# A change to a kernel

A Trainium2 kernel in Tile. Each change is traced through the code before it is run; then its result is given, and at the end why.

## The reference

~~~python
import jax, jax.numpy as jnp
from jax import lax
import numpy as np
D_MODEL = 1024
BATCH = 1
SEQ = 2048
DEPTH = 1
DEC_BATCH = 8
DEC_SEQ = 1
PAST_LEN = 512
PAGE_SIZE = 128
D_MIX = D_MODEL
D_ATT = D_MIX // 2
D_CHK = D_MIX - D_ATT
HEAD_DIM = 64
N_HEADS = D_ATT // HEAD_DIM
CHUNK = 128
CH_GROUP = 128
N_GROUPS = D_CHK // CH_GROUP
Q_BLOCK = 128
EPS = 1e-6
SCALE = HEAD_DIM ** -0.5
SPLIT_IDX = (D_ATT, 2 * D_ATT, 3 * D_ATT, 3 * D_ATT + N_HEADS, 4 * D_ATT + N_HEADS,
             4 * D_ATT + N_HEADS + D_CHK, 4 * D_ATT + N_HEADS + 2 * D_CHK)
D_IN = 4 * D_ATT + N_HEADS + 3 * D_CHK
kernel_name = 'hymba_fox_chunk_gmlp_decode_step'
def rms_norm(x, g):
    xf = x.astype(jnp.float32)
    y = xf * lax.rsqrt(jnp.mean(xf * xf, axis=-1, keepdims=True) + EPS)
    return (y * g.astype(jnp.float32)).astype(x.dtype)
def branch_inputs(x, g_norm, w_in, b_f, g_q, g_k, g_v):
    B, S, _ = x.shape
    h = rms_norm(x, g_norm)
    p = h @ w_in
    q, k, v, fz, za, u, gv, zc = jnp.split(p, SPLIT_IDX, axis=-1)
    q = rms_norm(q.reshape(B, S, N_HEADS, HEAD_DIM), g_q)
    k = rms_norm(k.reshape(B, S, N_HEADS, HEAD_DIM), g_k)
    v = v.reshape(B, S, N_HEADS, HEAD_DIM)
    logf = jax.nn.log_sigmoid((fz + b_f).astype(jnp.float32))
    u = u.reshape(B, S, N_GROUPS, CH_GROUP)
    gv = rms_norm(gv.reshape(B, S, N_GROUPS, CH_GROUP), g_v.reshape(N_GROUPS, CH_GROUP))
    return q, k, v, logf, za, u, gv, zc
def fox_prompt(q, k, v, logf):
    f32 = jnp.float32
    B, S, H, Dh = q.shape
    c = jnp.cumsum(logf, axis=1).transpose(0, 2, 1)
    kf = k.astype(f32)
    vf = v.astype(f32)
    qf = q.astype(f32)
    pos_k = jnp.arange(S)
    def block(i):
        start = i * Q_BLOCK
        qb = lax.dynamic_slice_in_dim(qf, start, Q_BLOCK, axis=1)
        cb = lax.dynamic_slice_in_dim(c, start, Q_BLOCK, axis=2)
        s = jnp.einsum('bqhd,bkhd->bhqk', qb, kf) * SCALE
        s = s + cb[:, :, :, None] - c[:, :, None, :]
        pos_q = start + jnp.arange(Q_BLOCK)
        s = jnp.where(pos_k[None, :] <= pos_q[:, None], s, -jnp.inf)
        pr = jax.nn.softmax(s, axis=-1)
        return jnp.einsum('bhqk,bkhd->bqhd', pr, vf)
    o = lax.map(block, jnp.arange(S // Q_BLOCK))
    return o.transpose(1, 0, 2, 3, 4).reshape(B, S, H, Dh)
def fox_sample(q, k, v, logf, k_past, v_past, logf_past):
    f32 = jnp.float32
    P = k_past.shape[1]
    T = q.shape[1]
    kk = jnp.concatenate([k_past.astype(f32), k.astype(f32)], axis=1)
    vv = jnp.concatenate([v_past.astype(f32), v.astype(f32)], axis=1)
    c = jnp.cumsum(jnp.concatenate([logf_past.astype(f32), logf], axis=1), axis=1).transpose(0, 2, 1)
    s = jnp.einsum('bqhd,bkhd->bhqk', q.astype(f32), kk) * SCALE
    s = s + c[:, :, P:, None] - c[:, :, None, :]
    mask = jnp.arange(P + T)[None, :] <= (P + jnp.arange(T))[:, None]
    s = jnp.where(mask, s, -jnp.inf)
    pr = jax.nn.softmax(s, axis=-1)
    return jnp.einsum('bhqk,bkhd->bqhd', pr, vv)
def chunk_mix(gv, w_s, b_s):
    B, S, G, C = gv.shape
    n = -(-S // CHUNK)
    vp = jnp.pad(gv, ((0, 0), (0, n * CHUNK - S), (0, 0), (0, 0))).reshape(B, n, CHUNK, G, C)
    w = w_s * jnp.tril(jnp.ones((CHUNK, CHUNK), w_s.dtype))
    s = jnp.einsum('gts,bnsgc->bntgc', w, vp) + b_s.T[None, None, :, :, None]
    return s.reshape(B, n * CHUNK, G, C)[:, :S]
def merge(x, attn, za, mix, u, zc, w_out):
    B, S, _ = x.shape
    a = attn.astype(x.dtype).reshape(B, S, D_ATT) * jax.nn.silu(za)
    m = (u * mix.astype(x.dtype)).reshape(B, S, D_CHK) * jax.nn.silu(zc)
    return x + jnp.concatenate([a, m], axis=-1) @ w_out
def setup_inputs(seed: int = 0) -> dict:
    key = jax.random.key(seed)
    ks = jax.random.split(key, 16)
    f32 = jnp.float32
    n_pages = PAST_LEN // PAGE_SIZE
    n_used = DEC_BATCH * n_pages
    n_phys = n_used + (n_used + 3) // 4
    nrm = jax.random.normal
    x_prompt = nrm(ks[0], (BATCH, SEQ, D_MODEL), f32)
    x_sample = nrm(ks[1], (DEC_BATCH, DEC_SEQ, D_MODEL), f32)
    cache_k = nrm(ks[2], (DEPTH, n_phys, PAGE_SIZE, N_HEADS, HEAD_DIM), f32)
    cache_v = nrm(ks[3], (DEPTH, n_phys, PAGE_SIZE, N_HEADS, HEAD_DIM), f32)
    cache_logf = jax.nn.log_sigmoid(3.0 + nrm(ks[4], (DEPTH, n_phys, PAGE_SIZE, N_HEADS), f32))
    page_table = jax.random.permutation(ks[5], n_phys)[:n_used].reshape(DEC_BATCH, n_pages).astype(jnp.int32)
    g_norm = 1.0 + 0.02 * nrm(ks[6], (DEPTH, D_MODEL), f32)
    w_in = nrm(ks[7], (DEPTH, D_MODEL, D_IN), f32) * D_MODEL ** -0.5
    b_f = 3.0 + 0.5 * nrm(ks[8], (DEPTH, N_HEADS), f32)
    g_q = 1.0 + 0.02 * nrm(ks[9], (DEPTH, HEAD_DIM), f32)
    g_k = 1.0 + 0.02 * nrm(ks[10], (DEPTH, HEAD_DIM), f32)
    g_v = 1.0 + 0.02 * nrm(ks[11], (DEPTH, D_CHK), f32)
    w_s = nrm(ks[12], (DEPTH, N_GROUPS, CHUNK, CHUNK), f32) * CHUNK ** -0.5
    b_s = 1.0 + 0.1 * nrm(ks[13], (DEPTH, N_GROUPS, CHUNK), f32)
    w_out = nrm(ks[14], (DEPTH, D_MIX, D_MODEL), f32) * D_MIX ** -0.5
    return {'x_prompt': x_prompt, 'x_sample': x_sample, 'cache_k': cache_k, 'cache_v': cache_v,
            'cache_logf': cache_logf, 'page_table': page_table, 'g_norm': g_norm, 'w_in': w_in,
            'b_f': b_f, 'g_q': g_q, 'g_k': g_k, 'g_v': g_v, 'w_s': w_s, 'b_s': b_s, 'w_out': w_out}
def reference(x_prompt, x_sample, cache_k, cache_v, cache_logf, page_table, g_norm, w_in,
              b_f, g_q, g_k, g_v, w_s, b_s, w_out):
    DB = x_sample.shape[0]
    P = page_table.shape[1] * PAGE_SIZE
    xp, xs = x_prompt, x_sample
    kp_l, vp_l, lp_l, ks_l, vs_l, ls_l, gs_l = [], [], [], [], [], [], []
    for l in range(DEPTH):
        q, k, v, logf, za, u, gv, zc = branch_inputs(xp, g_norm[l], w_in[l], b_f[l], g_q[l], g_k[l], g_v[l])
        attn = fox_prompt(q, k, v, logf)
        mix = chunk_mix(gv, w_s[l], b_s[l])
        xp = merge(xp, attn, za, mix, u, zc, w_out[l])
        kp_l.append(k); vp_l.append(v); lp_l.append(logf)
        q2, k2, v2, logf2, za2, u2, gv2, zc2 = branch_inputs(xs, g_norm[l], w_in[l], b_f[l], g_q[l], g_k[l], g_v[l])
        k_past = cache_k[l][page_table].reshape(DB, P, N_HEADS, HEAD_DIM)
        v_past = cache_v[l][page_table].reshape(DB, P, N_HEADS, HEAD_DIM)
        logf_past = cache_logf[l][page_table].reshape(DB, P, N_HEADS)
        attn2 = fox_sample(q2, k2, v2, logf2, k_past, v_past, logf_past)
        mix2 = chunk_mix(gv2, w_s[l], b_s[l])
        xs = merge(xs, attn2, za2, mix2, u2, zc2, w_out[l])
        ks_l.append(k2); vs_l.append(v2); ls_l.append(logf2); gs_l.append(gv2)
    k_prompt = jnp.stack(kp_l); v_prompt = jnp.stack(vp_l); logf_prompt = jnp.stack(lp_l)
    k_sample = jnp.stack(ks_l); v_sample = jnp.stack(vs_l); logf_sample = jnp.stack(ls_l)
    gv_sample = jnp.stack(gs_l)
    return (xp, xs, k_prompt, v_prompt, logf_prompt, k_sample, v_sample, logf_sample, gv_sample)
_drawn_inputs = setup_inputs
def setup_inputs(seed=0):
    import zlib
    import numpy as np
    out = dict(_drawn_inputs(seed))
    spreads = {}
    factors = {'cache_logf': 3.08, 'g_norm': 2.721, 'g_q': 25.047, 'g_v': 7.463}
    for name, (base, spread) in spreads.items():
        noise = np.random.default_rng([zlib.crc32(name.encode()), seed]).standard_normal(out[name].shape)
        drawn = base * np.exp(spread * noise) if base else spread * noise
        out[name] = __import__('jax').numpy.asarray(drawn.astype(out[name].dtype))
    for name, factor in factors.items():
        out[name] = (out[name] * factor).astype(out[name].dtype)
    return out
~~~

## The kernel

This version passes the check below. Parts that the changes do not touch are left out, as marked.

~~~python
from contextlib import ExitStack
import concourse.bass as bass
import concourse.tile as tile
from concourse import bass_utils, mybir
from concourse.masks import make_identity
from concourse._compat import with_exitstack
F32 = mybir.dt.float32
F32R = mybir.dt.float32r
BF16 = mybir.dt.bfloat16
I32 = mybir.dt.int32
AF = mybir.ActivationFunctionType
ALU = mybir.AluOpType
AX = mybir.AxisListType
PSUM = bass.MemoryType.PSUM
DRAM = bass.MemoryType.DRAM
P = 128
SEQ = 2048
D = 1024
KT = D // P
NT = SEQ // P
NH = 8
HD = 64
NG = 4
EPS = 1e-6
SCALE = HD ** -0.5
BIG = 1e30
DB = 8
NPG = 4
D_IN = 3592
OQ, OK, OV, OF = 0, 512, 1024, 1536
OZA, OU, OGV, OZC = 1544, 2056, 2568, 3080
NCP = 2
FILL = 0.85
LAG = 4600.0
AVLAG = 3
WK = 10
FGAP = 3000.0
NSC = 3
NTP = 2
NAV = 2
KB0 = (0, 4, 12, 24)
QCS = (0, 1, 2, 3)
POOLSUM = (1, 3)
MLEAD = 1.5
MOFF = 0.2
DEC = 7
@with_exitstack
def hymba_step(ctx, tc, x_prompt, x_sample, cache_k, cache_v, cache_logf, page_table, g_norm, w_in,
               b_f, g_q, g_k, g_v, w_s, b_s, w_out,
               y_prompt, y_sample, k_prompt, v_prompt, logf_prompt,
               k_sample, v_sample, logf_sample, gv_sample):
    nc = tc.nc
    n_phys = cache_k.shape[1]
    x = x_prompt[0]
    xs = x_sample.rearrange("b s d -> (b s) d")
    w = w_in[0]
    wo = w_out[0]
    y = y_prompt[0]
    ys = y_sample.rearrange("b s d -> (b s) d")
    k_out = k_prompt[0, 0].rearrange("s h d -> s (h d)")
    v_out = v_prompt[0, 0].rearrange("s h d -> s (h d)")
    lf_out = logf_prompt[0, 0]
    ks_out = k_sample[0].rearrange("b s h d -> (b s) (h d)")
    vs_out = v_sample[0].rearrange("b s h d -> (b s) (h d)")
    lfs_out = logf_sample[0].rearrange("b s h -> (b s) h")
    gvs_out = gv_sample[0].rearrange("b s g c -> (b s) (g c)")
    ck = cache_k[0].rearrange("n p h d -> n p (h d)")
    cv = cache_v[0].rearrange("n p h d -> n p (h d)")
    clf = cache_logf[0]
    const = ctx.enter_context(tc.tile_pool(name="const", bufs=1))
    big = ctx.enter_context(tc.tile_pool(name="big", bufs=16))
    med = ctx.enter_context(tc.tile_pool(name="med", bufs=11))
    wk = ctx.enter_context(tc.tile_pool(name="wk", bufs=WK))
    sm = ctx.enter_context(tc.tile_pool(name="sm", bufs=12))
    dr = ctx.enter_context(tc.tile_pool(name="dr", bufs=1, space=DRAM))
    cnt = [0]
    def tname(t):
        cnt[0] += 1
        return f"{t}_{cnt[0]}"
    def s8(dt=F32, t="s8"):
        return big.tile([P, 2048], dt, tag="s8", name=tname(t))
    def s4(dt=F32, t="s4"):
        return med.tile([P, D], dt, tag="s4", name=tname(t))
    def raw2():
        return med.tile([P, 512], F32, tag="raw", bufs=3, name=tname("raw"))
    def s2(dt=F32, t="s2"):
        return wk.tile([P, 512], dt, tag="t2", name=tname(t))
    def small(n):
        return sm.tile([P, 8], F32, tag="sm", name=tname("sm"))[:, :n]
    pool_of = {}
    def bank(tag, n=512):
        pool, bufs = pool_of[tag]
        return pool.tile([P, n], F32, tag=tag, bufs=bufs, name=tname(tag))
    class Pe:
        clock = 0.0
        waiting = []
    def pe(ns):
        Pe.clock += ns
    def later(ns, fn):
        Pe.waiting.append((Pe.clock + ns, len(Pe.waiting), fn))
    def pump(all_=False):
        while Pe.waiting and (all_ or Pe.waiting[0][0] <= Pe.clock):
            Pe.waiting.pop(0)[2]()
    def mm(out, lhsT, rhs, start, stop, ns):
        nc.tensor.matmul(out, lhsT, rhs, start=start, stop=stop)
        pe(ns)
    def transpose(out, in_, idn):
        nc.tensor.transpose(out, in_, idn)
        pe(109)
    ctx.enter_context(tc.manual_schedule(engines={mybir.EngineType.PE}))
    ident = const.tile([P, P], F32, name="ident")
    make_identity(nc, ident)
    identb = const.tile([P, P], BF16, name="identb")
    nc.vector.tensor_copy(identb, ident)
    maskf = s2(t="maskf")[:, :P]
    nc.gpsimd.memset(maskf, 0.0)
    nc.gpsimd.affine_select(maskf, maskf, pattern=[[-1, P]], compare_op=ALU.is_ge, fill=BIG,
                            base=0, channel_multiplier=1)
    maskb = const.tile([P, 2, P], BF16, name="maskb")
    nc.vector.tensor_copy(maskb[:, 0], maskf)
    maskg = s2(t="maskg")[:, :P]
    nc.gpsimd.memset(maskg, 0.0)
    nc.gpsimd.affine_select(maskg, maskg, pattern=[[1, P]], compare_op=ALU.is_ge, fill=BIG,
                            base=0, channel_multiplier=-1)
    nc.vector.tensor_copy(maskb[:, 1], maskg)
    mhalf = const.tile([P, 8], F32, name="mhalf")
    nc.gpsimd.memset(mhalf, -0.5)
    zero1 = const.tile([P, 1], F32, name="zero1")
    nc.gpsimd.memset(zero1, 0.0)
    pt_sb = const.tile([1, DB * NPG], I32, name="pt_sb")
    nc.gpsimd.dma_start(pt_sb, page_table.rearrange("b n -> (b n)").unsqueeze(0))
    gT = const.tile([P, KT], F32, name="gT")
    nc.scalar.dma_start(gT, g_norm[0].rearrange("(k p) -> p k", p=P), allow_slow_non_contiguous=True)
    gqk = const.tile([P, 2, HD], F32, name="gqk")
    nc.gpsimd.dma_start(gqk[:, 0], g_q[0].partition_broadcast(P))
    nc.gpsimd.dma_start(gqk[:, 1], g_k[0].partition_broadcast(P))
    nc.vector.tensor_scalar(gqk[:, 0], gqk[:, 0], -SCALE, None, op0=ALU.mult)
    bfb = const.tile([P, NH], F32, name="bfb")
    nc.gpsimd.dma_start(bfb, b_f[0].partition_broadcast(P))
    gvT = const.tile([P, NG], F32, name="gvT")
    nc.gpsimd.dma_start(gvT, g_v[0].rearrange("(g c) -> c g", g=NG), allow_slow_non_contiguous=True)
    bsb = const.tile([P, NG, P], F32, name="bsb")
    nc.gpsimd.dma_start(bsb.rearrange("p g t -> p (g t)"),
                        b_s[0].rearrange("g t -> (g t)").partition_broadcast(P))
    w00 = const.tile([DB, NG], F32, name="w00")
    nc.gpsimd.dma_start(w00, w_s[0][:, 0, 0].partition_broadcast(DB), allow_slow_non_contiguous=True)
    fz_all = const.tile([P, NT, NH], F32, name="fz_all")
    last = const.tile([NH, 4], F32, name="last")
    kbias = const.tile([P, NH, 40], F32, name="kbias")
    qref = const.tile([P, NH, 4], F32, name="qref")
    wst = s4(F32R, "wst").rearrange("s (g t) -> s g t", g=NG)
    hTs = const.tile([P, KT, 40], F32R, name="hTs")
    qk_hi = dr.tile([2 * 512, SEQ], F32, name="qk_hi")
    qk_lo = dr.tile([2 * 512, SEQ], F32, name="qk_lo")
    v_st = dr.tile([SEQ, NH, P], F32, name="v_st")
    mixT = dr.tile([512, SEQ], F32, name="mixT")
    mT = dr.tile([512, SEQ], F32, name="mT")
    zT = dr.tile([512, SEQ], F32, name="zT")
    aT = dr.tile([2, 512, SEQ], F32, name="aT")
    cT = dr.tile([NH, SEQ], F32, name="cT")
    rT = dr.tile([NH, SEQ], F32, name="rT")
    p_s = dr.tile([DB, D_IN], F32, name="p_s")
    q_s = dr.tile([DB, 512], F32, name="q_s")
    ones_d = dr.tile([2, SEQ], F32, name="ones_d")
    mrow = dr.tile([NH, 2, SEQ], F32, name="mrow")
    lastd = dr.tile([NH, 4], F32, name="lastd")
    tiny = dr.tile([3, DB, NH], F32, name="tiny")
    def rstd_of(ss, n, rows, inv_n):
        r = small(n)[:rows]
        nc.gpsimd.tensor_scalar(r, ss, inv_n, EPS, op0=ALU.mult, op1=ALU.add)
        nc.gpsimd.tensor_tensor(r, r, mhalf[:rows, :n], op=ALU.pow)
        return r
    def split(hi, lo, src, eng):
        if eng == "act":
            nc.scalar.copy(hi, src)
        else:
            nc.gpsimd.tensor_scalar(hi, src, 1.0, 0.0, op0=ALU.mult, op1=ALU.add)
        nc.vector.tensor_tensor(lo, src, hi.bitcast(F32), op=ALU.subtract)
    def split_weights(hi, lo, src, g, eng):
        if eng == "act":
            nc.scalar.activation(hi, src, AF.Copy, scale=g)
        else:
            nc.gpsimd.tensor_scalar(hi, src, g, 0.0, op0=ALU.mult, op1=ALU.add)
        nc.vector.scalar_tensor_tensor(lo, src, g, hi.bitcast(F32), op0=ALU.mult, op1=ALU.subtract)
    def log_sigmoid(out, z, rows, n):
        a, b, c, e = (s2(t="lsig")[:rows, :n] for _ in range(4))
        nc.vector.tensor_scalar(a, z, -1.0, None, op0=ALU.mult)
        nc.vector.tensor_tensor(a, a, z, op=ALU.min)
        nc.scalar.activation(e, a, AF.Exp, bias=zero1[:rows])
        nc.vector.tensor_scalar(b, e, 2.0, None, op0=ALU.add)
        nc.vector.reciprocal(b, b)
        nc.vector.tensor_tensor(b, b, e, op=ALU.mult)
        nc.vector.tensor_tensor(a, b, b, op=ALU.mult)
        nc.vector.tensor_scalar(c, a, 1.0 / 17.0, None, op0=ALU.mult)
        for k in range(15, 1, -2):
            nc.vector.scalar_tensor_tensor(c, c, 1.0 / k, a, op0=ALU.add, op1=ALU.mult)
        nc.vector.tensor_scalar(b, b, 2.0, None, op0=ALU.mult)
        nc.vector.scalar_tensor_tensor(c, c, 1.0, b, op0=ALU.add, op1=ALU.mult)
        nc.vector.scalar_tensor_tensor(out, z, 0.0, c, op0=ALU.min, op1=ALU.subtract)
    def load_unit(segs, raws=None):
        n = sum(m for _, m in segs)
        out = []
        for k in range(KT):
# ... lines 204 to 210 left out
            split_weights(hi[:, k % 2], lo[:, k % 2], raw, gT[:, k:k + 1], "pool" if k % 2 else "act")
            out.append((hi[:, k % 2], lo[:, k % 2]))
        return out
    hT = []
    def norm_tile(xa, xv, rows=P):
        nc.sync.dma_start(xv, xa)
        junk = wk.tile([P, D], BF16, tag="t2", name=tname("junk"))[:rows]
        ss = small(1)[:rows]
        nc.scalar.activation(junk, xv, AF.Square, bias=zero1[:rows], accum_out=ss)
        r = rstd_of(ss, 1, rows, 1.0 / D)
        nc.vector.tensor_scalar(xv, xv, r, None, op0=ALU.mult)
        return xv
    xpair = {}
    def norm_prompt(i):
        if i < NT - 2:
            if i % 2 == 0:
                xpair[i // 2] = s8(t="xp")
            xv = xpair[i // 2][:, (i % 2) * D:(i % 2 + 1) * D]
        else:
            xv = s4(t="xt")
        return norm_tile(x[i * P:(i + 1) * P], xv)
    def turn_tile(i, hv):
        c, j = i // 2, i % 2
        if j == 0:
            hT.append(tuple(s8(F32R, t).rearrange("p (k t) -> p k t", k=KT) for t in ("hh", "hl")))
        hi, lo = hT[c]
        for b in range(2):
            pt = bank("tp")
            for k in range(4):
                kk = 4 * b + k
                transpose(pt[:, k * P:(k + 1) * P], hv[:, kk * P:(kk + 1) * P], ident)
            p3 = pt.rearrange("p (k t) -> p k t", k=4)
            sl = (slice(None), slice(4 * b, 4 * b + 4), slice(j * P, (j + 1) * P))
            split(hi[sl], lo[sl], p3, "act")
    def turn_sample(hv):
        pt = bank("tp")
        for k in range(KT):
            transpose(pt[:, k * DB:(k + 1) * DB], hv[:, k * P:(k + 1) * P], ident[:DB, :DB])
        p3 = pt[:, :KT * DB].rearrange("p (k t) -> p k t", k=KT)
        nc.vector.memset(hTs.bitcast(F32), 0.0)
        split(hTs[:, :, 0:DB], hTs[:, :, 32:32 + DB], p3, "act")
    def tok_products(unit, n, i):
        hi, lo = hT[i // 2]
        t = slice((i % 2) * P, (i % 2 + 1) * P)
        po = bank("acc")
        for k in range(KT):
            wh, wl = unit[k]
            mm(po[:, :n], hi[:, k, t], wh, k == 0, False, n * 0.422)
            mm(po[:, :n], hi[:, k, t], wl, False, False, n * 0.422)
            mm(po[:, :n], lo[:, k, t], wh, False, k == KT - 1, n * 0.422)
            pump()
        return po
    def sample_products(unit, n, segs):
        po = bank("acc")
        for k in range(KT):
            wh, wl = unit[k]
# ... lines 267 to 276 left out
    def normed(src, n, width, rows=P):
        sq = s2(t="sq")[:rows, :n * width]
        nc.scalar.activation(sq, src, AF.Square, bias=zero1[:rows])
        ss = small(n)[:rows]
        nc.vector.tensor_reduce(ss, sq.rearrange("p (n d) -> p n d", n=n), axis=AX.X, op=ALU.add)
        r = rstd_of(ss, n, rows, 1.0 / width)
        o = s2(t="nrm")[:rows]
        ov = o[:, :n * width].rearrange("p (n d) -> p n d", n=n)
        nc.vector.tensor_tensor(ov, src.rearrange("p (n d) -> p n d", n=n),
                                r.unsqueeze(2).to_broadcast([rows, n, width]), op=ALU.mult)
        return o, ov
    def mul_g(ov, a, b, gap, width, rows=P):
        nc.vector.tensor_tensor(ov[:, a:b], ov[:, a:b], gap.unsqueeze(1).to_broadcast([rows, b - a, width]),
                                op=ALU.mult)
    def qkv_tile(u, unit, i):
        po = tok_products(unit, 392 if u == 3 else 384, i)
        t0 = i * P
        hs = list(range(6 * u, 6 * u + 6))
        nq = len([h for h in hs if h < 8])
        nk = len([h for h in hs if 8 <= h < 16])
        nv = len([h for h in hs if h >= 16])
        m = nq + nk
        if m:
# ... lines 300 to 308 left out
            def turn():
                pt = bank("tp")
                for j in range(m // 2):
                    transpose(pt[:, j * P:(j + 1) * P], o[:, j * P:(j + 1) * P], ident)
                hi, lo = s2(F32R, "qkh")[:, :cols], s2(F32R, "qkl")[:, :cols]
                split(hi, lo, pt[:, :cols], "act")
                for src, dst in ((hi, qk_hi), (lo, qk_lo)):
                    nc.sync.dma_start(dst[f0:f0 + cols, t0:t0 + P].rearrange("(j p) t -> p j t", p=P),
                                      src.rearrange("p (j t) -> p j t", t=P).bitcast(F32))
            later(LAG, turn)
        if nv:
            c0 = m * HD
# ... lines 321 to 332 left out
    def gv_tile(unit, i):
        po = tok_products(unit, 512, i)
        o, ov = normed(po, NG, P)
        hi, lo = s2(F32R, "gvh"), s2(F32R, "gvl")
        split(hi, lo, o, "pool")
        def mix():
            mx = s2(t="mx")
            mx3 = mx.rearrange("c (g t) -> c g t", g=NG)
            for b in range(2):
                pm = bank("pm").rearrange("c (g t) -> c g t", g=2)
                for g2 in range(2):
                    g = 2 * b + g2
# ... lines 345 to 352 left out
            nc.sync.dma_start(mixT[:, i * P:(i + 1) * P].rearrange("(g c) t -> c g t", c=P), mx3)
        later(LAG, mix)
    def feat_steps(po, unit, f0, cp):
        for cc in range(2):
            hi, lo = hT[2 * cp + cc]
            pv = po[:, cc * 256:(cc + 1) * 256]
            for k in range(KT):
                wh, wl = unit[k]
                a, b = wh[:, f0:f0 + P], wl[:, f0:f0 + P]
                mm(pv, a, hi[:, k], k == 0, False, 109)
                mm(pv, a, lo[:, k], False, False, 109)
                mm(pv, b, hi[:, k], False, k == KT - 1, 109)
                yield 327
    def run_steps(g):
        for _ in g:
            pump()
    def twice_silu(po):
        th, sz = s2(t="th"), s2(t="sz")
        nc.scalar.activation(th, po, AF.Tanh, bias=zero1, scale=0.5)
        nc.vector.scalar_tensor_tensor(sz, th, 1.0, po, op0=ALU.add, op1=ALU.mult)
        return sz
    def cols_of(t, f, cp):
        return t[f * P:(f + 1) * P, cp * 512:(cp + 1) * 512]
    def u_steps(unit, f0, f, cp, tag):
        mx = s2(t="mxu")
        nc.sync.dma_start(mx, cols_of(mixT, f, cp))
        po = bank(tag)
        yield from feat_steps(po, unit, f0, cp)
        nc.vector.scalar_tensor_tensor(mx, mx, 0.5, po, op0=ALU.mult, op1=ALU.mult)
        return mx
    def zc_steps(unit, f0, f, cp, tag, mx):
        po = bank(tag)
        yield from feat_steps(po, unit, f0, cp)
        sz = twice_silu(po)
        nc.gpsimd.tensor_tensor(mx, mx, sz, op=ALU.mult)
        nc.sync.dma_start(cols_of(mT, f, cp), mx)
    def za_steps(unit, f0, f, cp, tag):
        po = bank(tag)
        yield from feat_steps(po, unit, f0, cp)
        nc.sync.dma_start(cols_of(zT, f, cp), twice_silu(po))
    def uz_steps(uu, fu, uc, fc, f, cp, tag):
        mx = yield from u_steps(uu, fu, f, cp, tag)
        yield from zc_steps(uc, fc, f, cp, tag, mx)
    def gates():
# ... lines 397 to 406 left out
        def turn():
            for b in range(4):
                pt = bank("tp")
                for j in range(4):
                    transpose(pt[:NH, j * P:(j + 1) * P], lf3[:, 4 * b + j], ident)
                lT, cs = s2(t="lT")[:NH], s2(t="cs")[:NH]
                nc.scalar.copy(lT, pt[:NH])
# ... lines 414 to 416 left out
                nc.sync.dma_start(cT[:, b * 512:(b + 1) * 512], cs)
                css.append(cs)
            later(8000, turn_back)
        def turn_back():
            nc.sync.dma_start(lastd, last)
            nc.vector.memset(qref, 0.0)
            nc.sync.dma_start(qref[:, :, 1:4], lastd[:, 0:3].partition_broadcast(P),
                              allow_slow_non_contiguous=True)
            pt = bank("tp")
            for n in range(NT):
                transpose(pt[:, n * NH:(n + 1) * NH], css[n // 4][:, (n % 4) * P:(n % 4 + 1) * P], ident[:NH, :NH])
            cK = pt[:, :NT * NH].rearrange("p (n h) -> p h n", h=NH)
            for c in range(4):
                o, n = KB0[c], 4 * c + 4
                nc.vector.tensor_tensor(kbias[:, :, o:o + n], qref[:, :, c:c + 1].to_broadcast([P, NH, n]),
                                        cK[:, :, :n], op=ALU.subtract)
        later(8000, turn)
    B = DB
    BH = DB * NH
    am_s = dr.tile([B, D], F32, name="am_s")
    z_s = dr.tile([B, 512], F32, name="z_s")
    o_s = dr.tile([B, 512], F32, name="o_s")
    def silu2(z):
        th = s2(t="th")[:B]
        nc.scalar.activation(th, z, AF.Tanh, bias=zero1[:B], scale=0.5)
        nc.vector.scalar_tensor_tensor(th, th, 1.0, z, op0=ALU.add, op1=ALU.mult)
        return th
    def from_ps(o, n=512):
        t = s2(t="ps")[:B, :n]
        nc.sync.dma_start(t, p_s[:, o:o + n])
        return t
# ... lines 448 to 462 left out
    def decode_qk():
        nc.sync.dma_start(vs_out, p_s[:, OV:OV + 512])
        qk = []
        for (gi, o) in ((0, OQ), (1, OK)):
            t, ov = normed(from_ps(o), NH, HD, rows=B)
            mul_g(ov, 0, NH, gqk[:B, gi], HD, rows=B)
            qk.append(t)
        qn, kn = qk
        nc.sync.dma_start(ks_out, kn)
# ... lines 472 to 474 left out
        sself = small(NH)[:B]
        nc.vector.tensor_reduce(sself, t.rearrange("p (n d) -> p n d", n=NH), axis=AX.X, op=ALU.add)
        nc.sync.dma_start(tiny[1], sself)
        fz2 = from_ps(OF, NH)
# ... lines 479 to 482 left out
        nc.sync.dma_start(tiny[0], lf2)
    dmas = [None, None]
    def page_loads(b, half, jobs):
        prev = dmas.pop(0)
        for g in range(2):
            at = pt_sb[0:1, b * NPG + 2 * half + g:b * NPG + 2 * half + g + 1]
            with (tc.issue_after(prev.ins) if prev is not None else ExitStack()):
                reg = nc.sync.value_load(at, min_val=0, max_val=n_phys - 1)
            for src, dst in jobs:
                ins = nc.sync.dma_start(dst(g), src[bass.ds(reg, 1)].rearrange("o p f -> (o p) f"))
        dmas.append(ins)
    def decode_attention():
        keep = s4(t="keep")
        lfp, sc, prT = (keep[:, i * NPG * BH:(i + 1) * NPG * BH].rearrange("p (n m) -> p n m", n=NPG)
                        for i in range(3))
        for b in range(B):
            qb = s2(t="qb")
            nc.sync.dma_start(qb, q_s[b].partition_broadcast(P))
            for half in range(2):
                kb = s4(t="kb")
                page_loads(b, half, [(ck, lambda g: kb[:, g * 512:(g + 1) * 512]),
                                     (clf, lambda g: lfp[:, 2 * half + g, b * NH:(b + 1) * NH])])
                k3 = kb.rearrange("p (g f) -> p g f", g=2)
                nc.gpsimd.tensor_tensor(k3, k3, qb.unsqueeze(1).to_broadcast([P, 2, 512]), op=ALU.mult)
                nc.vector.tensor_reduce(sc[:, 2 * half:2 * half + 2, b * NH:(b + 1) * NH],
                                        kb.rearrange("p (g n d) -> p g n d", g=2, n=NH), axis=AX.X, op=ALU.add)
                yield
        yield
        run_av(0)
        one, lfT, cc = (s2(t=t)[:BH] for t in ("one", "lfT", "cc"))
        nc.vector.memset(one, 1.0)
        pt = bank("tp")
        for g in range(NPG):
            transpose(pt[:BH, g * P:(g + 1) * P], lfp[:, g], ident)
        nc.scalar.copy(lfT, pt[:BH])
        nc.vector.tensor_tensor_scan(cc, one, lfT, 0.0, op0=ALU.mult, op1=ALU.add)
        pt = bank("tp")
        for g in range(NPG):
            transpose(pt[:BH, g * P:(g + 1) * P], sc[:, g], ident)
        lg = s2(t="lg")[:BH]
        nc.vector.tensor_tensor(lg, cc, pt[:BH], op=ALU.add)
# ... lines 524 to 527 left out
        nc.vector.tensor_tensor(own[:, 0:1], own[:, 0:1], cc[:, 511:512], op=ALU.add)
        nc.vector.tensor_reduce(own[:, 2:3], lg, axis=AX.X, op=ALU.min)
        nc.vector.tensor_tensor(own[:, 2:3], own[:, 2:3], own[:, 0:1], op=ALU.min)
        nc.scalar.activation(lg, lg, AF.Exp, bias=own[:, 2:3], scale=-1.0, accum_out=own[:, 3:4])
        nc.scalar.activation(own[:, 4:5], own[:, 0:1], AF.Exp, bias=own[:, 2:3], scale=-1.0)
        nc.vector.tensor_tensor(own[:, 5:6], own[:, 3:4], own[:, 4:5], op=ALU.add)
        nc.vector.reciprocal(own[:, 6:7], own[:, 5:6])
        nc.vector.tensor_scalar(lg, lg, own[:, 6:7], None, op0=ALU.mult)
        nc.vector.tensor_tensor(own[:, 7:8], own[:, 4:5], own[:, 6:7], op=ALU.mult)
        nc.sync.dma_start(tiny[2].rearrange("b (h o) -> (b h) o", o=1), own[:, 7:8])
        yield
        yield
        run_av(0)
        pt = bank("tp")
        for g in range(NPG):
            transpose(pt[:, g * BH:(g + 1) * BH], lg[:, g * P:(g + 1) * P], ident[:BH, :BH])
        nc.scalar.copy(prT, pt[:, :NPG * BH].rearrange("p (n m) -> p n m", n=NPG))
        onef, oner = keep[:, 768:776], const.tile([P, 8], F32R, name="oner")
# ... lines 546 to 548 left out
        for b in range(B):
            vbs = []
            for half in range(2):
                vb = s4(t="vb")
                page_loads(b, half, [(cv, lambda g: vb[:, g * 512:(g + 1) * 512])])
                v4 = vb.rearrange("p (g n d) -> p g n d", g=2, n=NH)
                pr = prT[:, 2 * half:2 * half + 2, b * NH:(b + 1) * NH]
                nc.gpsimd.tensor_tensor(v4, v4, pr.unsqueeze(3).to_broadcast([P, 2, NH, HD]), op=ALU.mult)
                nc.gpsimd.tensor_tensor(vb[:, :512], vb[:, :512], vb[:, 512:], op=ALU.add)
                vbs.append(vb[:, :512])
                yield
            nc.gpsimd.tensor_tensor(vbs[0], vbs[0], vbs[1], op=ALU.add)
            hi, lo = s2(F32R, "vh"), s2(F32R, "vl")
            split(hi, lo, vbs[0], "pool")
            def summed(b=b, hi=hi, lo=lo):
                po = bank("tp")
                mm(po[:8], oner, hi, True, False, 216)
                mm(po[:8], oner, lo, False, True, 216)
                t = s2(t="ob")[:1]
                nc.scalar.copy(t, po[:1])
                nc.sync.dma_start(o_s[b:b + 1], t)
            later(8000, summed)
    def decode_out():
        am = s4(t="am")[:B]
# ... lines 573 to 585 left out
    def out_sample(am):
        pt = bank("tp")
        for k in range(KT):
            transpose(pt[:, k * B:(k + 1) * B], am[:, k * P:(k + 1) * P], ident[:B, :B])
        p3 = pt[:, :KT * B].rearrange("p (k t) -> p k t", k=KT)
        amT = s2(F32R, "amTs")[:, :KT * 40].rearrange("p (k t) -> p k t", k=KT)
# ... lines 592 to 596 left out
        for f in range(2):
            po = bank("acc")
            for k in range(KT):
                wh, wl = (t[:, f * 512:(f + 1) * 512] for t in wo_hl[k])
# ... lines 601 to 608 left out
    SEGS = [[(0, 384)], [(384, 384)], [(768, 384)], [(1152, 392)],
            [(OGV, 512)], [(OU, 256), (OZC, 256)], [(OU + 256, 256), (OZC + 256, 256)], [(OZA, 512)]]
    WID = [sum(m for _, m in s) for s in SEGS]
    order = [3, 0, 1, 2, 4, 5, 6, 7]
    with ExitStack() as p1:
        psa = p1.enter_context(tc.tile_pool(name="psa", bufs=2, space=PSUM, reuse_waits="tile"))
        pool_of.update(acc=(psa, 4), tp=(psa, 2), pm=(psa, 2))
        normd = {0: norm_prompt(0)}
        raws = [s8(t="wraw") for _ in range(2)]
# ... lines 618 to 625 left out
        def mix_weights():
            wsp = bank("tp")
            for g in range(NG):
                transpose(wsp[:, g * P:(g + 1) * P], wsr[:, g * P:(g + 1) * P], ident)
            wsp3 = wsp.rearrange("s (g t) -> s g t", g=NG)
            split(wst[:, :, :P], wst[:, :, P:], wsp3, "act")
        for pos, u in enumerate(order):
            unit = units.pop(u)
            nxt = order[pos + 1] if pos + 1 < len(order) else None
            if u <= 4:
                for i in range(NT):
                    if pos == 0:
                        if i == 0:
                            turn_tile(0, normd.pop(0))
                        if i + 2 < NT:
                            normd[i + 2] = norm_prompt(i + 2)
                        elif i + 2 == NT:
                            normd["s"] = norm_tile(xs, s4(t="xt")[:DB], DB)
                        if i + 1 < NT:
                            turn_tile(i + 1, normd.pop(i + 1))
                        else:
                            turn_sample(normd.pop("s"))
                        if i == 3:
                            mix_weights()
                    if u <= 3:
                        qkv_tile(u, unit, i)
                    else:
                        gv_tile(unit, i)
                    if i == (NT - 1 if pos == 0 else 7) and nxt is not None:
                        units[nxt] = load_unit(SEGS[nxt])
                sample_products(unit, WID[u], SEGS[u])
                if u == 3:
                    gates()
            else:
                sample_products(unit, WID[u], SEGS[u])
                for cp in range(NCP):
                    if u < 7:
                        for f in range(2):
                            run_steps(uz_steps(unit, f * P, unit, 256 + f * P, 2 * (u - 5) + f, cp, "acc"))
                    else:
                        for f in range(4):
                            run_steps(za_steps(unit, f * P, f, cp, "acc"))
                    if cp == 0 and u != 6:
                        (decode_qk if u == 5 else decode_gate)()
                    if cp == 1 and nxt is not None:
                        units[nxt] = load_unit(SEGS[nxt])
        pump(all_=True)
    p2 = ctx.enter_context(ExitStack())
    psb = p2.enter_context(tc.tile_pool(name="psb", bufs=1, space=PSUM, reuse_waits="tile"))
    pool_of.update(sc=(psb, NSC), tp=(psb, NTP), av=(psb, NAV), fl=(psb, 1))
    def fill_weights(o):
        hi, lo = (s4(F32R, t).rearrange("p (k f) -> p k f", k=KT) for t in ("fh", "fl"))
        for half in range(2):
            raw = raw2().rearrange("p (k f) -> p k f", k=4)
            nc.sync.dma_start(raw, w[half * 512:(half + 1) * 512, o:o + P].rearrange("(k p) f -> p k f", p=P))
            for k in range(4):
                kk = 4 * half + k
                nc.gpsimd.tensor_scalar(raw[:, k], raw[:, k], gT[:, kk:kk + 1], 0.0, op0=ALU.mult, op1=ALU.add)
            sl = slice(4 * half, 4 * half + 4)
            nc.gpsimd.tensor_scalar(hi[:, sl], raw, 1.0, 0.0, op0=ALU.mult, op1=ALU.add)
            nc.gpsimd.tensor_tensor(lo[:, sl], raw, hi[:, sl].bitcast(F32), op=ALU.subtract)
        return [(hi[:, k], lo[:, k]) for k in range(KT)]
    def filler():
        jobs = [(o + f * P, f) for f in range(4) for o in (OZA, OU, OZC)] if NCP < 4 else []
        nxt = fill_weights(jobs[0][0]) if jobs else None
        mxs = {}
        for n, (o, f) in enumerate(jobs):
            unit = nxt
            if n + 1 < len(jobs):
                nxt = fill_weights(jobs[n + 1][0])
            for cp in range(NCP, 4):
# ... lines 697 to 700 left out
                else:
                    yield from zc_steps(unit, 0, f, cp, "fl", mxs.pop(cp))
                yield 0
    fgen = filler()
    debt, hold = [0.0], [0.0]
    def fill(ns):
        debt[0] += ns
        while debt[0] > 0 and Pe.clock >= hold[0]:
            got = next(fgen, None)
            if got is None:
                return
            if got == 0:
                hold[0] = Pe.clock + FGAP
            debt[0] -= got
    def load_head(h):
        k1, nb, k2, vst = s8(F32R, "k1"), s8(t="nb"), s8(F32R, "k2"), s8(F32R, "vst")
        b = 512 + h * HD
        nc.sync.dma_start(k1[:HD].bitcast(F32), qk_hi[b:b + HD])
        nc.sync.dma_start(k1[HD:].bitcast(F32), qk_lo[b:b + HD])
        q1 = load_hi(h, 0)
        nc.sync.dma_start(nb, cT[h].partition_broadcast(P))
        nc.sync.dma_start(k2[:HD].bitcast(F32), qk_hi[b:b + HD])
        nc.sync.dma_start(k2[HD:HD + 2].bitcast(F32), ones_d)
        v3 = vst.rearrange("p (n e) -> p n e", e=P)
        nc.sync.dma_start(v3.bitcast(F32), v_st[:, h].rearrange("(n p) e -> p n e", p=P))
        return dict(h=h, k1=k1, k2=k2, nb=nb, vst=v3, q1=q1)
    def pieces(nk):
        n = (nk + 511) // 512
        if nk % n == 0 and (nk // n) % 2 == 0 and nk // n >= 256:
            return [(a * (nk // n), nk // n) for a in range(n)]
        return [(a * 512, min(512, nk - a * 512)) for a in range(n)]
    def load_queries(h, c):
        t = s4(F32R, "q2")
        a, cs = h * HD, slice(c * 512, (c + 1) * 512)
        nc.sync.dma_start(t[:HD, :512].bitcast(F32), qk_hi[a:a + HD, cs])
        nc.sync.dma_start(t[HD:, :512].bitcast(F32), qk_hi[a:a + HD, cs])
        nc.sync.dma_start(t[:HD, 512:].bitcast(F32), qk_lo[a:a + HD, cs])
        nc.sync.dma_start(t[HD:HD + 2, 512:].bitcast(F32), mrow[h, :, cs])
        return t
    def load_hi(h, c):
        t = s4(F32R, "q1")
        a, cs = h * HD, slice(c * 1024, (c + 1) * 1024)
        nc.sync.dma_start(t[:HD].bitcast(F32), qk_hi[a:a + HD, cs])
        nc.sync.dma_start(t[HD:].bitcast(F32), qk_hi[a:a + HD, cs])
        return t
    def maxima(hd):
        h = hd["h"]
        mn = sm.tile([P, NT], F32, tag="mn", bufs=2, name=tname("mn"))
        for c in range(2):
            q = hd["q1"]
            if c == 0:
                hd["q1"] = load_hi(h, 1)
            for i in range(8 * c, 8 * c + 8):
                part = small(4)
                cut = pieces((i + 1) * P)
                for n, (c0, m) in enumerate(cut):
                    sp = bank("tp")[:, :m]
                    end = n == len(cut) - 1
                    mm(sp, q[:, (i % 8) * P:(i % 8 + 1) * P], hd["k1"][:, c0:c0 + m], True, not end, max(m, 256) * 0.422)
                    if end:
                        mm(sp[:, m - P:], identb, maskb[:, 0], False, True, 56)
                    nc.vector.tensor_tensor_reduce(out=sp, in0=sp, in1=hd["nb"][:, c0:c0 + m], scale=1.0,
                                                   scalar=(3.0e38 if n == 0 else part[:, n - 1:n]),
                                                   op0=ALU.add, op1=ALU.min,
                                                   accum_out=mn[:, i:i + 1] if end else part[:, n:n + 1])
                    yield m * 0.422
        md = sm.tile([P, NT], F32, tag="md", bufs=2, name=tname("md"))
        mx = sm.tile([P, 2, NT], F32R, tag="mx", bufs=2, name=tname("mx"))
        nc.gpsimd.tensor_tensor(md.rearrange("p (c n) -> p c n", c=4), qref[:, h].unsqueeze(2).to_broadcast([P, 4, 4]),
                                mn.rearrange("p (c n) -> p c n", c=4), op=ALU.subtract)
        nc.gpsimd.tensor_scalar(mx[:, 0], md, 1.0, 0.0, op0=ALU.mult, op1=ALU.add)
        nc.gpsimd.tensor_tensor(mx[:, 1], md, mx[:, 0].bitcast(F32), op=ALU.subtract)
        def turn():
            pt = bank("tp")
            transpose(pt[:2 * NT, :P], mx.rearrange("p r n -> p (r n)").bitcast(F32), ident)
            t = s2(t="mt")[:2 * NT, :P]
            nc.scalar.copy(t, pt[:2 * NT, :P])
            nc.sync.dma_start(mrow[h].rearrange("r (n p) -> (r n) p", p=P), t)
        later(2500, turn)
    avq = []
    def run_av(keep):
        while len(avq) > keep:
            avq.pop(0)()
    def values(hd):
        h = hd["h"]
        pump(all_=True)
        rs = sm.tile([P, NT], F32, tag="rs", bufs=2, name=tname("rs"))
        nxt = load_queries(h, QCS[0])
        for at, c in enumerate(QCS):
            q = nxt
            if at < 3:
                nxt = load_queries(h, QCS[at + 1])
            acc = aux[:, (at % 2) * 512:(at % 2 + 1) * 512]
            st = {}
            for kt in range(4 * c + 4):
                n0 = max(0, kt - 4 * c) * P
                ns = max(512 - n0, 256) * 0.422
                sp = bank("sc")
                ks = slice(kt * P, (kt + 1) * P)
                mm(sp[:, n0:], hd["k1"][:, ks], q[:, n0:512], True, False, ns)
                if kt >= 4 * c:
                    mm(sp[:, n0:n0 + P], identb, maskb[:, 1], False, False, 56)
                mm(sp[:, n0:], hd["k2"][:HD + 2, ks], q[:HD + 2, 512 + n0:], False, True, ns)
                p = acc if kt == 0 else s2(t="p")
                nc.scalar.activation(p[:, n0:], sp[:, n0:], AF.Exp, bias=kbias[:, h, KB0[c] + kt:KB0[c] + kt + 1], scale=-1.0)
                hi, lo = s2(F32R, "ph"), s2(F32R, "pl")
                split(hi[:, n0:], lo[:, n0:], p[:, n0:], "act")
                if kt > 0:
                    (nc.gpsimd if c in POOLSUM else nc.vector).tensor_tensor(acc[:, n0:], acc[:, n0:], p[:, n0:], op=ALU.add)
                def step(kt=kt, hi=hi, lo=lo, n0=n0, ns=ns, acc=acc, c=c, st=st):
                    if kt == 0:
                        st["av"] = bank("av")
                    av, fin = st["av"], kt == 4 * c + 3
                    mm(av[:, n0:], hd["vst"][:, kt], hi[:, n0:], kt == 0, False, ns)
                    mm(av[:, n0:], hd["vst"][:, kt], lo[:, n0:], False, fin, ns)
                    if fin:
                        t = s2(t="at")
                        nc.scalar.copy(t, av)
                        for e in range(2):
                            o = h * HD
                            nc.sync.dma_start(aT[e, o:o + HD, c * 512:(c + 1) * 512], t[e * HD:(e + 1) * HD])
                        pt = bank("tp")
                        for j in range(4):
                            transpose(pt[:, j * P:(j + 1) * P], acc[:, j * P:(j + 1) * P], ident)
                        nc.vector.tensor_reduce(rs[:, 4 * c:4 * c + 4], pt.rearrange("p (j k) -> p j k", j=4),
                                                axis=AX.X, op=ALU.add)
                avq.append(step)
                c0 = Pe.clock
                run_av(AVLAG)
                yield 2 * ns + Pe.clock - c0
        def done():
            nc.vector.reciprocal(rs, rs)
            pt = bank("tp")
            transpose(pt[:NT, :P], rs, ident)
            t = s2(t="rt")[:NT, :P]
            nc.scalar.copy(t, pt[:NT, :P])
            nc.sync.dma_start(rT[h].rearrange("(n p) -> n p", p=P), t)
        avq.append(lambda: later(2000, done))
    MT = 17408 * 0.422
    VT = 17408 * 0.422 * 4
    tiles = [0]
    def merge(vg, mg, ratio):
        vdone = mdone = 0.0
        while vg or mg:
            if mg and (not vg or mdone / MT <= (vdone / VT - MOFF) * MLEAD):
                c = next(mg, None)
                if c is None:
                    mg = None
                    continue
                mdone += c
            else:
                c = next(vg, None)
                if c is None:
                    vg = None
                    continue
                vdone += c
                tiles[0] += 1
                if tiles[0] % DEC == 0:
                    next(dgen, None)
            fill(c * ratio)
            pump()
    heads = {0: load_head(0)}
    aux = s8(t="aux")
    dgen = decode_attention()
    merge(None, maxima(heads[0]), 2.0)
    for h in range(NH):
        hd = heads.pop(h)
        if h + 1 < NH:
            heads[h + 1] = load_head(h + 1)
        merge(values(hd), maxima(heads[h + 1]) if h + 1 < NH else None, FILL)
    run_av(0)
    pump(all_=True)
    hold[0] = 0.0
    while next(fgen, None) is not None:
        pass
    p2.close()
    psc = ctx.enter_context(tc.tile_pool(name="psc", bufs=1, space=PSUM, reuse_waits="tile"))
    pool_of.update(acc=(psc, 5), tp=(psc, 3))
    wo_hl = []
    for k in range(KT):
        if k < 7:
            t = s8(F32R, "wo")
            hi, lo = t[:, :D], t[:, D:]
        else:
            hi, lo = s4(F32R, "woh"), s4(F32R, "wol")
        for b in range(2):
            raw = raw2()
            nc.sync.dma_start(raw, wo[k * P:(k + 1) * P, b * 512:(b + 1) * 512])
            split(hi[:, b * 512:(b + 1) * 512], lo[:, b * 512:(b + 1) * 512], raw, "pool" if b else "act")
        wo_hl.append((hi, lo))
    def rows_of(t, t0):
        return t[:, t0:t0 + P].rearrange("(k p) t -> p k t", p=P)
    def out_tile(i):
# ... lines 894 to 909 left out
        hi, lo = (s4(F32R, t).rearrange("p (k t) -> p k t", k=KT) for t in ("amh", "aml"))
        split(hi[:, 4:], lo[:, 4:], m4, "act")
        split(hi[:, :4], lo[:, :4], a4, "act")
        for f in range(2):
            fs = slice(f * 512, (f + 1) * 512)
            po = bank("acc")
            for n, k in enumerate((4, 5, 6, 7, 0, 1, 2, 3)):
                wh, wl = wo_hl[k]
# ... lines 918 to 925 left out
    for i, g in enumerate(outs):
# ... lines 927 to 931 left out
        if i == 13:
            next(gs, None)
_INS = ['x_prompt', 'x_sample', 'cache_k', 'cache_v', 'cache_logf', 'page_table', 'g_norm', 'w_in',
        'b_f', 'g_q', 'g_k', 'g_v', 'w_s', 'b_s', 'w_out']
_OUTS = [((1, 2048, 1024), 'float32'), ((8, 1, 1024), 'float32'), ((1, 1, 2048, 8, 64), 'float32'),
         ((1, 1, 2048, 8, 64), 'float32'), ((1, 1, 2048, 8), 'float32'), ((1, 8, 1, 8, 64), 'float32'),
         ((1, 8, 1, 8, 64), 'float32'), ((1, 8, 1, 8), 'float32'), ((1, 8, 1, 4, 128), 'float32')]
def kernel(**inputs):
# ... lines 940 to 946 left out
    for name in _INS:
        a = _np.ascontiguousarray(inputs[name])
        arrays[f"in_{name}_dram"] = a
        args.append(nc.dram_tensor(f"in_{name}_dram", a.shape, _mybir.dt.from_np(a.dtype), kind="ExternalInput").ap())
    for i, (shape, dtype) in enumerate(_OUTS):
        dt = _mybir.dt.from_np(_np.dtype(dtype))
        args.append(nc.dram_tensor(f"out_{i}_dram", shape, dt, kind="ExternalOutput").ap())
    with _tile.TileContext(nc, schedule_with_timeline_sim=True) as tc:
        hymba_step(tc, *args)
    r = _run(nc, [arrays], core_ids=[0])
    return tuple(r.results[0][f"out_{i}_dram"] for i in range(len(_OUTS)))
~~~

## The check

Each version is built for the chip and then run in the instruction-level simulator with its race detector on. The run must end, and the outputs must be finite and agree with the reference within bounds. A version can fail by a data race, a semaphore race, a deadlock, NaN or inf, wrong values, a read of memory that it has not written, or a refusal by the build. The simulator fills memory that was never written with NaN and refuses most reads of bytes that still belong to an earlier tile. Tile gives a tile its slot at its first write; tiles of one tag take their slots in the order in which the code first writes them, while other ready work may be reordered; a deadlock over slots is found when the kernel is built.

## Change 1, to the kernel above

~~~diff
--- before.py
+++ after.py
@@ -30,7 +30,7 @@
 OQ, OK, OV, OF = 0, 512, 1024, 1536
 OZA, OU, OGV, OZC = 1544, 2056, 2568, 3080
 NCP = 2
-FILL = 0.85
+FILL = 0.42
 LAG = 4600.0
 AVLAG = 3
 WK = 10
@@ -43,6 +43,7 @@
 POOLSUM = (1, 3)
 MLEAD = 1.5
 MOFF = 0.2
+ACLAG = 4000.0
 DEC = 7
 @with_exitstack
 def hymba_step(ctx, tc, x_prompt, x_sample, cache_k, cache_v, cache_logf, page_table, g_norm, w_in,
@@ -819,11 +820,13 @@
                         for e in range(2):
                             o = h * HD
                             nc.sync.dma_start(aT[e, o:o + HD, c * 512:(c + 1) * 512], t[e * HD:(e + 1) * HD])
-                        pt = bank("tp")
-                        for j in range(4):
-                            transpose(pt[:, j * P:(j + 1) * P], acc[:, j * P:(j + 1) * P], ident)
-                        nc.vector.tensor_reduce(rs[:, 4 * c:4 * c + 4], pt.rearrange("p (j k) -> p j k", j=4),
-                                                axis=AX.X, op=ALU.add)
+                        def add_up():
+                            pt = bank("tp")
+                            for j in range(4):
+                                transpose(pt[:, j * P:(j + 1) * P], acc[:, j * P:(j + 1) * P], ident)
+                            nc.vector.tensor_reduce(rs[:, 4 * c:4 * c + 4], pt.rearrange("p (j k) -> p j k", j=4),
+                                                    axis=AX.X, op=ALU.add)
+                        later(ACLAG, add_up)
                 avq.append(step)
                 c0 = Pe.clock
                 run_av(AVLAG)
@@ -835,7 +838,7 @@
             t = s2(t="rt")[:NT, :P]
             nc.scalar.copy(t, pt[:NT, :P])
             nc.sync.dma_start(rT[h].rearrange("(n p) -> n p", p=P), t)
-        avq.append(lambda: later(2000, done))
+        avq.append(lambda: later(ACLAG + 3000, done))
     MT = 17408 * 0.422
     VT = 17408 * 0.422 * 4
     tiles = [0]
~~~

### Trace

**Step 1, the hunks.**
- `FILL` goes from 0.85 to 0.42. It only scales `fill(c * ratio)`, which sets how much filler work is issued and so how fast `Pe.clock` advances.
- `ACLAG = 4000.0` is a new constant.
- In `values`/`step`, the four transposes of `acc` and the reduce into `rs[:, 4 * c:4 * c + 4]` move into `add_up`, queued by `later(ACLAG, add_up)`. This touches `aux` (two halves of 512 columns), a `tp` bank and `rs`.
- `done` is queued with 7000 instead of 2000.

**Step 2, operands and names.** `add_up` is defined inside `step`, whose defaults fix `acc` and `c` per call. `rs` and `hd` belong to one call of `values`. Late binding therefore picks no wrong name. The engine calls are the old ones, the shapes are unchanged, and no space is added.

**Step 3, `FILL`.** The leftover is drained by `while next(fgen, None) is not None`, after `hold[0] = 0.0`, so no filler product is lost. Filler total: 12 jobs x 2 column blocks x 16 steps x 327 = 125568 ns. Lines 697 to 700 are left out, but the printed `feat_steps` gives the count. Debt: the first merge gives about 14692. Each head with maxima gives (30249 + 7346) x 0.42 = 15790, and seven give 110530. The sum is 125222, so the filler is nearly used up when head 7 begins. The constant alone is harmless, but it slows the clock that releases `later` calls.

**Step 4, is `add_up` always issued before `acc` is rewritten?** The buffer is `acc = aux[:, (at % 2) * 512:(at % 2 + 1) * 512]`, one persistent tile. At `kt == 0`, `p = acc` and the activation overwrites it. Nothing renames the bytes. Tile orders accesses as traced, so a read traced after the overwrite is ordered after it and gets the new contents. The question is one of tracing order.

**Step 5, first trip, `at` 0 to `at` 2 (half 0).** `run_av(AVLAG)` leaves three steps queued, so the final step of c=0 runs at c=1, kt=2. Half 0 is rewritten at c=2, kt=0. PE time for c=1:
- kt=3: 432.1 + 432.1 = 864.3
- kt=4: 920.3
- kt=5: 324.1 + 56 + 432.1 = 812.2
- kt=6: 704.2
- kt=7: 704.2

The sum is 4005, just above 4000, so by time alone the pump after kt=7 issues it.

However, `pump` examines only `Pe.waiting[0]`, and the list is FIFO. `done` of the preceding head is queued at c=0, kt=2 with 7000. From there to the end of c=1, kt=7 there are 704 + 756 + 648 + 648 + 4005 = 6761 ns without filler. In head 7 the filler is nearly used up (step 3), so unless its last steps or other work add some 240 ns, `done` is not yet due and blocks `add_up`. This place is already suspect.

**Step 6, middle trip, `at` 1 to `at` 3 (half 1).** The final step of c=1 runs at c=2, kt=2, and half 1 is rewritten at c=3, kt=0. Nine tiles lie between, about 7000 ns. This is enough unless an entry with 8000 (`summed`) stands ahead, which depends on when `dgen` queues it. It is not needed for the verdict.

**Step 7, last trip, across the head boundary.** When `values(h)` ends, `avq` holds the steps for kt=13, 14, 15 and the lambda for `done`. `values(h + 1)` calls `pump(all_=True)` first, but the final step of c=3 has not run, so its `add_up` is not in `Pe.waiting` yet.
- At c=0, kt=0, the append makes five entries; kt=13 and kt=14 are popped.
- At kt=1, kt=15 is popped: `later(4000, add_up)` for half 1 (`at` = 3).
- At kt=2, the lambda is popped: `later(7000, done)`.
- At kt=3, kt=0 of the new head is popped.
- Next comes `at` = 1, c=1, kt=0: `acc` is half 1 again, and the activation overwrites it.

PE time from the queueing to the last pump before that write: kt=2 gives 216 + 56 = 272, kt=3 gives 272 + 432 = 704, in all 976 ns. Could other work supply the missing 3024? Maxima cannot start, since `(vdone / VT - MOFF)` is negative this early. Filler adds roughly one 327 ns step per tile, and even after a 3000 ns hold its catch-up is near 1260. `dgen` steps only at every seventh tile. So 4000 is not reached at an ordinary boundary, and none of the listed work plausibly reaches it at every boundary. The old code traced these transposes inside the final step, before this activation. That order is gone.

**Step 8, what `add_up` then reads.** It falls due after about 4000 ns. From c=0, kt=2 the tiles cost 272, 704, 756, 648, 648, 864. With filler steps in between, the release comes around c=1, kt=1 to kt=3. Half 1 then holds the new head's partial sums for queries 512 to 1023 over keys 0 to about 255 or 511. These go into the old head's `rs[:, 12:16]`. All bytes are written, and Tile's dependencies order each access, so neither a race nor an unwritten read follows.

**Step 9, finite or not?** A full row sum is at least about 1, because the row maximum is subtracted. A partial one has no such floor. `g_norm` is scaled by 2.721, so the forget logits have mean 3 and a spread near 2.7. The mean `logf` is then about -0.33. From query 1023 to key 383 that is about -210. Scores with `g_q` scaled by 25 have a spread near 25, so a best far key contributes around +75. Relative to the row maximum, the exponent is about -150 or lower. An fp32 exp below about -103 is exactly 0, so many columns sum to exactly 0 over all 128 partitions. `done` then runs `nc.vector.reciprocal(rs, rs)`: 1/0 gives inf, which goes through `rT`. The use of `rT` is in left-out lines of `out_tile`, but the inf arises in printed code.

**Step 10, deadlock.** `add_up` takes a `tp` bank and frees it through the reduce. No slot is taken for `acc` across the delay, because `aux` is persistent; `rs` does hold one, of the two that its tag has. This closes.

**Step 11, weighing.** The head-boundary overwrite of half 1 follows from the tracing order and recurs at the boundaries of heads 0 to 6. The blocking by `done` in step 5 comes second. The result would be wrong denominators for rows 1536 to 2047. Because partial sums underflow to zero, inf from the reciprocal is forecast ahead of merely finite wrong values.

Verdict before the run: it produces NaN or inf (chance of passing: 3 in 100).

### Result

The version produced NaN or inf.

~~~text
NonfiniteError: tp_1415_8028 has 307 nonfinite elements, 14.990234375%
~~~

## Trying a fix

Steps 7 and 9 found this. 307 elements at 14.990234375% mean 2048 in all, the `pt[:NT, :P]` of `done`, a `tp` bank. A repair must keep `acc` whole until `add_up` is traced; `aux` already has 2048 columns, so four quarters do that without shortening `ACLAG`.

~~~diff
--- before.py
+++ after.py
@@ -792,5 +792,5 @@
             if at < 3:
                 nxt = load_queries(h, QCS[at + 1])
-            acc = aux[:, (at % 2) * 512:(at % 2 + 1) * 512]
+            acc = aux[:, at * 512:(at + 1) * 512]
             st = {}
             for kt in range(4 * c + 4):
~~~

Quarters 0 to 2 are rewritten only after the next `pump(all_=True)`. Quarter 3 is rewritten at c=3 of the next head, about 17600 ns of PE time after its `add_up` is queued, beyond even an 8000 entry ahead in the list. This also closes step 5. No space is added. The small risk is a left-out line that uses columns 1024 to 2047 of `aux`, or a wrong value hidden so far. Chance of passing: 92 in 100.

The patched version passed the check.

The run confirms that four quarters of `aux` keep every sum whole; nothing ran on a chip. The patch cures the fault and gives up no delay, only columns 1024 to 2047, which no printed line used. Issuing the pending `add_up` before the `kt == 0` activation would also mend it. Whether step 5's queue ever blocked was not tested alone.

## Why change 1 failed

The rule comes from the code: accesses to bytes rewritten in place are ordered as traced, so a read put off past the next write takes the new contents, with no race to report. The first kernel was protected because its transposes stood in the final step, traced before that write. A chip would run the failing version in the same order and get wrong denominators: real harm, though not run.

The trace in hindsight. The forecast was right, by the right cause. Step 7 decided it; its 272 + 704 = 976 recounts. Step 9 gave the zero sums.

Step 6 is false in "about 7000 ns": the nine tiles cost 5 x 864.3 + 920.3 + 812.2 + 2 x 704.2, about 7462. Step 5 misses that its "unless" is met in head 7: its 6761 omits the old `add_up`'s four transposes, 436 ns. 7197 exceeds 7000, so `done` is due.

The patched version leaves the queue first in, first out and still passes, since a blocked `add_up` now has until the next head to be issued. The filler behaviour in steps 3 and 7 leans on partly left-out lines. The result settles nonfinite values against merely wrong finite ones.

To carry over. When a read of a buffer that is rewritten in place is deferred by a clock-driven queue, count the queued time against the next overwrite at every reuse, above all across the boundary of the outer loop.
